# A change to a kernel

A Trainium2 kernel in raw Bass. Each change is traced through the code before it is run; then its result is given, and at the end why.

## The inputs

From the reference program:

~~~python
D_MODEL = 1024
BATCH = 1
SEQ = 1024
DEPTH = 1
DEC_BATCH = 8
DEC_SEQ = 8
PAST_LEN = 4096
PAGE_SIZE = 128
POOL_WINDOWS = (2, 4, 8, 16)
POOL_GROUPS = len(POOL_WINDOWS)
POOL_GROUP_DIM = D_MODEL // 8
POOL_DIM = POOL_GROUPS * POOL_GROUP_DIM
POOL_STATE = max(POOL_WINDOWS) - 1
N_HEADS = 8
QK_NOPE = 64
QK_ROPE = 32
QK_HEAD = QK_NOPE + QK_ROPE
V_HEAD = 64
Q_LORA = 384
KV_LORA = 256
ATTN_DIM = N_HEADS * V_HEAD
ROPE_THETA = 10000.0
SCALE = QK_HEAD ** -0.5
Q_BLOCK = 128
NEG = -1e30
N_BRANCH = 2
OFF_KV = Q_LORA
OFF_KR = OFF_KV + KV_LORA
OFF_POOL = OFF_KR + QK_ROPE
OFF_GATE = OFF_POOL + POOL_DIM
IN_COLS = OFF_GATE + N_BRANCH * D_MODEL
PEER_HEADS = 8
PEER_NKEYS = 128
PEER_EXPERTS = PEER_NKEYS * PEER_NKEYS
PEER_QDIM = 256
PEER_HALF = PEER_QDIM // 2
PEER_TOPK = 16
PEER_BLOCK = 128
EPS = 1e-6
kernel_name = 'pool_mla_peer_hybrid_step'
~~~

The reference program's inputs, by name, type and shape:

~~~text
x_prompt: float32 [1, 1024, 1024]
x_sample: float32 [8, 8, 1024]
cache_ckv: float32 [1, 320, 128, 256]
cache_krope: float32 [1, 320, 128, 32]
state_pool: float32 [1, 8, 15, 512]
page_table: int32 [8, 32]
norm1_w: float32 [1, 1024]
w_in: float32 [1, 1024, 3232]
q_lat_norm_w: float32 [1, 384]
w_q_up: float32 [1, 384, 8, 96]
kv_lat_norm_w: float32 [1, 256]
w_uk: float32 [1, 256, 8, 64]
w_uv: float32 [1, 256, 8, 64]
q_norm_w: float32 [1, 96]
k_norm_w: float32 [1, 96]
w_attn_br: float32 [1, 512, 1024]
pool_lin_w: float32 [1, 4, 128, 128]
pool_scale: float32 [1, 512]
w_pool_br: float32 [1, 512, 1024]
w_out: float32 [1, 1024, 1024]
norm2_w: float32 [1, 1024]
peer_w_q: float32 [1, 1024, 2048]
peer_keys: float32 [1, 8, 2, 128, 128]
peer_u: float32 [1, 16384, 1024]
peer_v: float32 [1, 16384, 1024]
~~~

## The kernel

This version passes the check below. Parts that the changes do not touch are left out, as marked.

~~~python
from contextlib import ExitStack
import concourse.bass as bass
from concourse import mybir
F32 = mybir.dt.float32
U32 = mybir.dt.uint32
I32 = mybir.dt.int32
ALU = mybir.AluOpType
ACT = mybir.ActivationFunctionType
AX = mybir.AxisListType.X
ds = bass.ds
D, SEQ, DB, DQ = 1024, 1024, 8, 8
P = 128
KD = D // P
# ... lines 14 to 16 left out
H, DN, DR, DH = 8, 64, 32, 96
# ... lines 18 to 36 left out
class Arena:
    def __init__(self, tensor):
        self.tensor = tensor
    def at(self, word, parts, *dims):
        n = 1
        for d in dims:
            n *= d
        v = self.tensor[0:parts, word:word + n]
        if len(dims) == 2:
            return v.rearrange("p (a b) -> p a b", a=dims[0])
        if len(dims) == 3:
            return v.rearrange("p (a b c) -> p a b c", a=dims[0], b=dims[1])
        return v
# ... lines 50 to 57 left out
TOP = 52400
# ... lines 59 to 65 left out
def build(nc, I, O):
    with ExitStack() as ctx:
        ar = Arena(ctx.enter_context(nc.sbuf_tensor("arena", [P, TOP], F32)))
# ... lines 69 to 73 left out
        env = dict(nc=nc, I=I, O=O, ar=ar, C=C, const=const, ids=ar.at(LATE, P, N_IDS).bitcast(U32), gates=ar.at(LATE + N_IDS, P, N_IDS))
        for name, shape in (("new_rows", [NS, KL + DR]), ("s_dram", [ROUTES, P, 2 * NK]), ("h_dram", [TOK, D]), ("xn2_dram", [TOK, D]),
                            ("xns_dram", [P, KD, NS]), ("zls_dram", [P, G, NS]), ("qls_dram", [P, 2, H * NS]), ("qrs_dram", [DR, H * NS]),
                            ("kn_dram", [H * DN, SEQ]), ("kr_dram", [H * DR, SEQ]), ("vv_dram", [SEQ, H * DN])):
            env[name] = nc.dram_tensor(name, shape, F32, kind="Internal").ap()
        sem = lambda n: ctx.enter_context(nc.semaphore(n))
        ps = ctx.enter_context(nc.psum_tensor("ps", [P, 8, 512], F32))
        rt = Route(env, sem)
        ex = Experts(env, sem, ps, rt)
# ... lines 83 to 86 left out
        assert ex.end + GROUP_WORDS <= HALO, (ex.end, HALO)
        pr = Prompt(env, ex.end, ex.spare, sem, ps, rt, ex, groups)
        pg = Pages(env, ex.end, sem, ps, base + 8)
        sm = Sample(env, pg.end, ex.end, sem, ps, pg, pr)
        assert sm.end <= HALO, (sm.end, HALO)
        assert sm.last_store() <= route_slot(PT * H)
        block = ctx.enter_context(nc.Block())
        after = groups[1:] + [None]
        @block.sync
        def _(sp):
            pr.sync(Now(sp), groups[0], groups[1])
            main = Main("SP", sp, ex.sync(sp))
# ... lines 99 to 104 left out
        def _(pool):
            main = Main("POOL", pool, ex.pool(pool))
# ... lines 107 to 109 left out
        def _(act):
            pr.scalar(Now(act), groups[0])
            main = Main("ACT", act, ex.scalar(act))
# ... lines 113 to 118 left out
        def _(pe):
            pr.tensor(Now(pe), groups[0])
            main = Main("PE", pe, ex.tensor(pe))
# ... lines 122 to 127 left out
        def _(dve):
            pr.vector(Now(dve), groups[0])
            main = Main("DVE", dve, ex.vector(dve))
# ... lines 131 to 137 left out
def paced(i, tile, tiles, base):
# ... lines 139 to 141 left out
    while True:
# ... lines 143 to 146 left out
        assert rate < 20
class Main:
    def __init__(self, name, eng, program):
        self.name, self.eng, self.program, self.at = name, eng, program, 0
    def to(self, slot):
        while self.at < slot:
            next(self.program)
            self.at += 1
        return self.eng
# ... lines 156 to 161 left out
    def to(self, slot):
        return self.eng
# ... lines 164 to 173 left out
    def at(self, name, part=0.0):
        if self.base is None:
            return 0
        return int(self.begin[name] + part * (self.end[name] - self.begin[name]))
    def after(self, name, more=0):
# ... lines 179 to 181 left out
class Group:
    def __init__(self, i, tile0, tiles, base, rate):
        self.i, self.tile0, self.tiles, self.base = i, tile0, tiles, base
        self.T, self.first, self.last = tiles * P, i == 0, tile0 + tiles == PT
        self.N = self.T + (NS if self.first else 0)
# ... lines 187 to 229 left out
        self.at, self.after = p.at, p.after
# ... lines 231 to 234 left out
class Prompt:
    def __init__(self, env, r0, extra, sem, ps, rt, ex, groups):
        self.nc, self.I, self.O, self.C, self.env, self.ps, self.rt, self.ex, self.groups = (
            env["nc"], env["I"], env["O"], env["C"], env, ps, rt, ex, groups)
        self.ar, self.r0 = env["ar"], r0
        self.halo = self.ar.at(HALO, P, G, PAD)
        self.spread = self.ar.at(SPREAD, P, 6, P)
        w = extra
        def take(*dims):
# ... lines 244 to 248 left out
            return self.ar.at(w - n, P, *dims)
# ... lines 250 to 271 left out
        self.p_in = [sem(f"g_p_in{s}") for s in range(3)]
# ... lines 273 to 280 left out
    def buf(self, word, *dims, parts=P):
        return self.ar.at(self.r0 + word, parts, *dims)
# ... lines 283 to 294 left out
    def cT(self, g):
        return self.buf(11968, 2, g.N)
    def krT(self, g):
        return self.buf(12736, g.N)
    def sq(self, g):
        return self.buf(13120, 4, g.N)
    def rr(self, g, s):
        return self.buf(14656 + 384 * s, g.N)
    def tab(self, g, s):
        return self.buf(15424 + 384 * s, g.N)
    def rot(self, g, s):
        return self.buf(16192 + 384 * s, g.N)
    def zl(self, g):
        return self.buf(15424, G, g.N)
    def raw(self, g):
        return self.buf(16960, 6, g.N)
    def part(self, s):
        return self.buf(19264 + 400 * s, 400)
    def vv(self):
        return self.buf(6144, PT, 512)
    def kT(self, s):
        return self.buf(10240 + 1024 * s, SEQ)
    def pr(self, s):
        return self.buf(12288 + 1024 * s, SEQ)
    def prT(self):
        return self.buf(14336, SEQ)
    def stats(self):
        return self.buf(15360, 16)
    def attn(self, g):
        return self.buf(16960, g.tiles, 512)
    def attnT(self, g):
        return self.buf(18496, 4, g.T)
    def m_ring(self, s):
        return self.buf((3072, 9216)[s], 24, P)
    def sig(self, g, s):
        return self.buf(16960 + 768 * s, 2, g.T)
    def prod(self, g):
        return self.buf(6144, 2, g.T)
    def mixed(self, g):
        return self.buf(12288, KD, g.T)
    def w_out(self, k):
        return self.buf((6912, 7936, 3072, 4096, 5120, 0, 1024, 2048)[k], D)
    def x_row(self, t):
        return self.buf(9216 + D * t, D)
    def xn2(self, t):
        return self.buf(15424 + D * t, D)
    def norm2(self):
        return self.buf(18496, D)
    def xn2T(self, g):
# ... lines 344 to 349 stand in the diff
        return self.buf(9216 + 768 * s, g.tiles, 2, NK)
    def cols(self, g):
        return slice(g.col0, g.col0 + g.T)
    def x_need(self, g):
        return 16 * (g.i + 2)
    def tabs_need(self, g):
        return 32 * (g.i + 2)
    def outs_need(self, g):
        return 16 * (13 + 2 * g.i + (1 if g.last else 0))
    def v_need(self, par, tile):
        return 16 * ((tile + 1 - par) // 2)
    def sync(self, main, g, following):
        if g.first:
            self.begin(main, g)
        self.load_weights(main, g)
        self.keep(main, g)
        self.load_keys(main, g)
        self.load_merge(main, g)
        self.keep_rows(main, g)
        if following is not None:
            self.begin(main, following)
        self.keep_scores(main, g)
    def begin(self, main, g):
        sp = main.to(0 if g.first else self.groups[g.i - 1].at("s1"))
        I, cols = self.I, self.cols(g)
        if g.first:
            sp.dma_start(self.xnT(g)[:, :, 0:g.T], I["xT"][:, :, cols]).then_inc(self.x_in, 16)
            sp.dma_start(self.xnT(g)[:, :, g.T:], I["xT"][:, :, SEQ:SEQ + NS]).then_inc(self.x_in, 16)
            sp.dma_start(self.env["const"][:, 0:CONST_COLS], I["consts"]).then_inc(self.consts_in, 16)
        else:
            sp.wait_ge(self.rows_stored, 32 * g.tile0)
            sp.wait_ge(self.tp_done, g.tile0)
            sp.dma_start(self.xnT(g), I["xT"][:, :, cols]).then_inc(self.x_in, 16)
        for j in range(3):
            self.load_item(sp, g, j)
        for s, name in enumerate(("cos", "sin")):
            sp.dma_start(self.tab(g, s)[:, 0:g.T], I[name][:, cols]).then_inc(self.tabs_in, 16)
            if g.first:
                sp.dma_start(self.tab(g, s)[:, g.T:], I[name][:, SEQ:SEQ + NS]).then_inc(self.tabs_in, 16)
        if g.first:
            sp.dma_start(self.spread[0:H], I["spread"]).then_inc(self.units_in, 16)
            for c in range(G):
                sp.dma_start(self.us4[c][:, :, 0:STATE], I["stateT"][:, c, :, :]).then_inc(self.state_in, 16)
            sp.dma_start(self.wukT[0:DN], I["w_ukT"]).then_inc(self.ukT_in, 16)
    def load_item(self, sp, g, j):
        I = self.I
        src = I["w_front"][j] if j < 11 else I["w_qu"][j - 11] if j < 15 else I[("w_uv", "w_uk", "pool_lin")[j - 15]]
        width = 1024 if j < 11 else 768 if j < 15 else (1024, 1024, 512)[j - 15]
        sp.dma_start(self.slot(j % 3)[:, 0:width], src).then_inc(self.w_in[j % 3], 16)
# ... lines 399 to 408 left out
    def keep(self, main, g):
        O, T = self.O, g.T
        sp = main.to(g.after("q5"))
# ... lines 412 to 415 left out
        if g.first:
# ... lines 417 to 423 left out
        if g.first:
            sp.wait_ge(self.sample_out, 2)
            sp.dma_start(self.env["new_rows"], self.rows[0:NS]).then_inc(self.out_stored, 16)
        sp = main.to(g.after("sq5"))
        sp.wait_ge(self.z_done, 4 * g.i + 4)
        if g.last:
            sp.dma_start(O["poolT"], self.halo[:, :, 1:PAD]).then_inc(self.out_stored, 16)
        if g.first:
            for c in range(G):
                sp.dma_start(O["poolsT"][:, c, :, :], self.us4[c][:, :, DQ:DQ + STATE]).then_inc(self.out_stored, 16)
        for s in range(6):
            sp = main.to(g.after(f"sk{s}", 1))
            sp.wait_ge(self.head_out, 12 * g.i + 7 + s)
            dst = self.env["kn_dram"][s * P:(s + 1) * P, self.cols(g)] if s < 4 else self.env["kr_dram"][(s - 4) * P:(s - 3) * P, self.cols(g)]
            sp.dma_start(dst, self.raw(g)[:, s, 0:g.T]).then_inc(self.k_stored, 16)
        if g.first:
            sp.wait_ge(self.zl_done, 4)
            sp.wait_ge(self.sample_out, 5)
            sp.dma_start(self.env["zls_dram"], self.zls).then_inc(self.out_stored, 16)
            sp.dma_start(self.env["qls_dram"], self.qlat0).then_inc(self.out_stored, 16)
            sp.dma_start(self.env["qrs_dram"], self.qrope0[64:96, :]).then_inc(self.out_stored, 16)
    def load_key(self, sp, g, h):
        n, kT = (g.tile0 + g.tiles) * P, self.kT(h % 2)
        sp.dma_start(kT[0:DN, 0:n], self.env["kn_dram"][h * DN:(h + 1) * DN, 0:n]).then_inc(self.kT_in[h % 2], 16)
        sp.dma_start(kT[64:96, 0:n], self.env["kr_dram"][h * DR:(h + 1) * DR, 0:n]).then_inc(self.kT_in[h % 2], 16)
    def load_keys(self, main, g):
        sp = main.to(g.after("sk5", 2))
        tiles = g.tile0 + g.tiles
        sp.wait_ge(self.k_stored, 96 * (g.i + 1))
        sp.wait_ge(self.out_stored, self.outs_need(g))
        for par in range(2):
            sp.wait_ge(self.v_stored[par], self.v_need(par, tiles))
        sp.wait_ge(self.zl_done, 4 * g.i + 4)
        for h in range(2):
            self.load_key(sp, g, h)
        sp.dma_start(self.vv()[:, 0:tiles, :], self.env["vv_dram"][0:tiles * P, :].rearrange("(t p) c -> p t c", p=P)).then_inc(self.vv_in, 16)
        for h in range(2, H):
            u = (h - 1) * g.tiles
            sp = main.to(g.after(f"a{max(u - 3, 0)}"))
            sp.wait_ge(self.s_done, g.unit0 + u)
            self.load_key(sp, g, h)
    def load_merge(self, main, g):
        I, last = self.I, len(g.units) - 1
        sp = main.to(g.after(f"a{last - 2}"))
        sp.wait_ge(self.s_done, g.unit0 + last + 1)
        sp.dma_start(self.m_ring(0), I["w_merge"][0]).then_inc(self.m_in[0], 16)
        sp = main.to(g.after("a_end"))
        sp.wait_ge(self.pv_done, g.unit0 + last + 1)
        sp.dma_start(self.m_ring(1), I["w_merge"][1]).then_inc(self.m_in[1], 16)
        for k in range(2):
            sp.dma_start(self.w_out(k), I["w_out"][:, k, :]).then_inc(self.wout_in[0], 16)
        for d in range(2, KD):
# ... lines 476 to 481 stand in the diff
            sp.dma_start(self.w_out(k), I["w_out"][:, k, :]).then_inc(self.wout_in[1], 16)
        sp = main.to(g.after("gate7"))
        sp.wait_ge(self.gate_done, KD * g.i + 8)
        for k in range(5, KD):
            sp.dma_start(self.w_out(k), I["w_out"][:, k, :]).then_inc(self.wout_in[2], 16)
        sp = main.to(g.after("branch7"))
        sp.wait_ge(self.branch_done, KD * g.i + 8)
        for t in range(g.tiles):
            sp.dma_start(self.x_row(t), I["x_tok"][(g.tile0 + t) * P:(g.tile0 + t + 1) * P, :]).then_inc(self.res_in, 16)
        sp.dma_start(self.norm2(), I["norm2"]).then_inc(self.res_in, 16)
    def keep_rows(self, main, g):
        env = self.env
        for t in range(g.tiles):
            tile = g.tile0 + t
            dst = slice(tile * P, (tile + 1) * P)
            sp = main.to(g.at(f"tp{t}"))
            sp.wait_ge(self.h_out, tile + 1)
            sp.dma_start(env["h_dram"][dst, :], self.x_row(t)).then_inc(self.rows_stored, 16)
            sp.wait_ge(self.xn2_done, tile + 1)
            sp.dma_start(env["xn2_dram"][dst, :], self.xn2(t)).then_inc(self.rows_stored, 16)
            if t == 0:
                sp.wait_ge(self.h_done, g.tile0 + g.tiles)
                for j in range(2):
                    self.load_peer(sp, g, j)
        self.load_peer(sp, g, 2)
        sp = main.to(g.at("s0"))
        sp.wait_ge(self.rows_stored, 32 * (g.tile0 + g.tiles))
        if g.first:
            for j in range(4):
# ... lines 511 to 523 stand in the diff
            if g.first and h >= 4:
                self.rt.load(sp, h - 4)
            sp = main.to(g.after(f"s{2 * h + 2}" if h + 1 < H else "s_end"))
            sp.wait_ge(self.k_out, 16 * g.i + 2 * h + 2)
            i, m = h % 4, h // 4
            for j in range(4):
                dst = by_unit[g.tile0:g.tile0 + g.tiles, 4 * m + j, 32 * i:32 * i + 32, :].rearrange("t p c -> p t c")
                sp.dma_start(dst, self.score_rows(g, h % 2)[32 * j:32 * j + 32].rearrange("p t s k -> p t (s k)")).then_inc(self.stored[h % 2], 16)
            if h == 3:
                sp = main.to(g.after("s8", 1))
                for b in range(2):
                    sp.wait_ge(self.stored[b], 256 * g.i + 128)
        sp = main.to(g.after("s_end", 1))
        for b in range(2):
            sp.wait_ge(self.stored[b], 256 * (g.i + 1))
    def tensor(self, main, g):
        self.pe_project(main, g)
        self.pe_heads(main, g)
        self.pe_attention(main, g)
        self.pe_merge(main, g)
        self.pe_out(main, g)
        self.pe_scores(main, g)
    def pe_sum(self, pe, g, bank, n, lo, start, stop):
        sq = self.sq(g)
        for k in range(n):
            last = self.nc.tensor.matmul(self.ps[:, bank, 0:g.N], self.C["ones"], sq[:, lo + k, :], start=start and k == 0, stop=stop and k == n - 1)
        last.then_inc(self.ss_done, 1)
    def pe_project(self, main, g):
        t, ps, i, N = self.nc.tensor, self.ps, g.i, g.N
        xnT = self.xnT(g)
        pe = main.to(g.at("sum_x"))
        if g.first:
            pe.wait_ge(self.consts_in, 16)
        need(pe, self.k_out, 16 * i)
        for half in range(2):
            pe.wait_ge(self.sq_done, 4 * i + half + 1)
            self.pe_sum(pe, g, 4, 4, 0, half == 0, half == 1)
        for j in range(11):
            if j == 4:
                pe = main.to(g.at("sum_q"))
                pe.wait_ge(self.sq_done, 4 * i + 3)
                self.pe_sum(pe, g, 5, 3, 0, True, True)
            if j == 7:
                pe = main.to(g.at("sum_kv"))
                pe.wait_ge(self.sq_done, 4 * i + 4)
                pe.wait_ge(self.std_done, 3 * i + 1)
                self.pe_sum(pe, g, 4, 2, 0, True, True)
            pe = main.to(g.at(f"chunk{j}"))
            item = 18 * i + j
            pe.wait_ge(self.w_in[item % 3], 16 * (item // 3 + 1))
# ... lines 574 to 583 left out
    def pe_pick(self, pe, g, u):
# ... lines 585 to 591 left out
        elif u < 6:
            pick, rows = self.C["pick_quad"][:, 4 - 4 * (u - 4):12 - 4 * (u - 4)], P
        elif u < 10:
# ... lines 595 to 598 left out
    def pe_spread(self, main, g, which, name):
        for s in range(6):
# ... lines 601 to 609 left out
            if g.first and which == 0 and s == 0:
                pe.wait_ge(self.units_in, 16)
            self.nc.tensor.matmul(self.ps[:, 6 + s % 2, 0:g.N], self.spread[0:H, s, :], self.rr(g, which)[0:H], start=True, stop=True).then_inc(self.spread_done, 1)
    def pe_heads(self, main, g):
        t, ps, i, N, T = self.nc.tensor, self.ps, g.i, g.N, g.T
        qlat, cT = self.qlat(g), self.cT(g)
        for u in range(6):
# ... lines 617 to 624 left out
            elif 2 <= u < 4:
                pe.wait_ge(self.up_out, 8 * i + u - 1)
            elif u == 4:
                pe.wait_ge(self.kr_out, i + 1)
            elif u == 5:
# ... lines 630 to 638 left out
        for n in range(g.tiles):
# ... lines 640 to 645 left out
            elif n >= 2:
# ... lines 647 to 651 left out
        if g.first:
# ... lines 653 to 658 left out
        for u in range(4):
# ... lines 660 to 664 left out
            elif u >= 2:
# ... lines 666 to 670 left out
            if u == 0:
                pe.wait_ge(self.std_done, 3 * i + 2)
                if g.first:
# ... lines 674 to 679 left out
        for c in range(G):
# ... lines 681 to 685 left out
            elif c >= 2:
# ... lines 687 to 690 left out
        if g.first:
# ... lines 692 to 698 left out
    def pe_attention(self, main, g):
        t, ps, i = self.nc.tensor, self.ps, g.i
        qT, vv, prT = self.qT(g), self.vv(), self.prT()
        n = len(g.units)
        def scores(pe, u):
# ... lines 704 to 706 left out
            if u == 0:
                pe.wait_ge(self.zl_done, 4 * i + 4)
                pe.wait_ge(self.head_out, 12 * i + 12)
                if g.first:
# ... lines 711 to 767 left out
        t, ps, i, T = self.nc.tensor, self.ps, g.i, g.T
        xnT, attnT, zl = self.xnT(g), self.attnT(g), self.zl(g)
        for d in range(KD):
            pe, ring = main.to(g.at(f"gate{d}")), self.m_ring(d % 2)
            if d == 0:
                pe.wait_ge(self.at_out, g.tile0 + g.tiles)
            pe.wait_ge(self.m_in[d % 2], 16 * (4 * i + d // 2 + 1))
            if d >= 2:
                pe.wait_ge(self.sig_done, KD * i + d - 1)
            for a in range(2):
                for k in range(KD):
                    main.to(g.at(f"gate{d}", (a * KD + k) / 16))
                    last = t.matmul(ps[:, 2 + 2 * (d % 2) + a, 0:T], ring[:, a * KD + k, :], xnT[:, k, 0:T], start=k == 0, stop=k == KD - 1)
            last.then_inc(self.gate_done, 1)
            pe = main.to(g.at(f"branch{d}"))
            if d:
                pe.wait_ge(self.mix_done, KD * i + d)
            for a, src in enumerate((attnT, zl)):
                for k in range(4):
                    main.to(g.at(f"branch{d}", (a * 4 + k) / 8))
                    last = t.matmul(ps[:, 6 + a, 0:T], ring[:, 16 + 4 * a + k, :], src[:, k, 0:T], start=k == 0, stop=k == 3)
            last.then_inc(self.branch_done, 1)
    def pe_out(self, main, g):
        t, ps, i, mixed = self.nc.tensor, self.ps, g.i, self.mixed(g)
        for k in range(KD):
            pe = main.to(g.at(f"out{k}"))
            if k == 0:
                pe.wait_ge(self.mix_done, KD * i + KD)
            if k in (0, 2, 5):
                pe.wait_ge(self.wout_in[(0, 0, 1, 1, 1, 2)[k]], (32 if k == 0 else 48) * (i + 1))
            for q in range(g.tiles):
                main.to(g.at(f"out{k}", q / g.tiles))
                for c in range(2):
                    last = t.matmul(ps[:, 2 + 2 * q + c, :], mixed[:, k, q * P:(q + 1) * P], self.w_out(k)[:, c * 512:(c + 1) * 512],
                                    start=k == 0, stop=k == KD - 1)
                if k == KD - 1:
                    last.then_inc(self.h_done, 1)
        for q in range(g.tiles):
            pe = main.to(g.at(f"tp{q}"))
            pe.wait_ge(self.xn2_done, g.tile0 + q + 1)
            for k in range(KD):
                last = t.transpose(ps[:, 2 + 2 * q + k // 4, (k % 4) * P:(k % 4 + 1) * P], self.xn2(q)[:, k * P:(k + 1) * P], self.C["ident"])
            last.then_inc(self.tp_done, 1)
    def pe_scores(self, main, g):
        t, ps, i, T = self.nc.tensor, self.ps, g.i, g.T
        xn2T = self.xn2T(g)
        def keys(pe, j):
            n = 16 * i + j
            pe.wait_ge(self.q_out, n + 1)
# ... lines 817 to 823 stand in the diff
            n = 16 * i + j
            pe = main.to(g.at(f"s{j}"))
            if j == 0:
# ... lines 827 to 836 stand in the diff
        keys(main.to(g.at("s_end")), 2 * H - 1)
    def scalar(self, main, g):
        self.act_project(main, g)
        self.act_heads(main, g)
        self.act_attention(main, g)
        self.act_merge(main, g)
        self.act_out(main, g)
        self.act_scores(main, g)
    def act_project(self, main, g):
        s, ps, i, N = self.nc.scalar, self.ps, g.i, g.N
        xnT, sq, qlat, cT, uP = self.xnT(g), self.sq(g), self.qlat(g), self.cT(g), self.uP(g)
        act = main.to(g.at("sum_x") - 1)
        act.wait_ge(self.x_in, self.x_need(g))
        need(act, self.k_done, 16 * i)
        for half in range(2):
            if half:
                act.wait_ge(self.ss_done, 4 * i + 1)
            s.activation(sq[:, :, :], xnT[:, 4 * half:4 * half + 4, :], ACT.Square).then_inc(self.sq_done, 1)
        act = main.to(g.after("sum_x"))
        act.wait_ge(self.ss_done, 4 * i + 2)
        if g.first:
            act.wait_ge(self.consts_in, 16)
        s.activation(self.rr(g, 0), ps[:, 4, 0:N], ACT.Sqrt, bias=self.C["eps"], scale=1.0 / D).then_inc(self.std_done, 1)
        for j in range(9):
            bank = ps[:, 2 + j % 2, 0:N]
            act = main.to(g.after(f"chunk{j}"))
            act.wait_ge(self.chunk_done, 11 * i + j + 1)
            if j < 3:
                sq_step = s.activation(sq[:, j, :], bank, ACT.Square)
                if j == 2:
                    sq_step.then_inc(self.sq_done, 1)
                s.activation(qlat[:, j, :], bank, ACT.Copy).then_inc(self.chunk_out, 1)
            elif j < 5:
                if j == 3:
                    act.wait_ge(self.ss_done, 4 * i + 3)
                sq_step = s.activation(sq[:, j - 3, :], bank, ACT.Square)
                if j == 4:
                    sq_step.then_inc(self.sq_done, 1)
                s.activation(cT[:, j - 3, :], bank, ACT.Copy).then_inc(self.chunk_out, 1)
            else:
                s.activation(uP[:, j - 5, PAD:], bank, ACT.Copy).then_inc(self.chunk_out, 1)
            if j == 4:
                s.activation(self.rr(g, 1), ps[:, 5, 0:N], ACT.Sqrt, bias=self.C["eps"], scale=1.0 / QL).then_inc(self.std_done, 1)
            if j == 7:
                act.wait_ge(self.ss_done, 4 * i + 4)
                act.wait_ge(self.xn_done, KD * i + KD)
                s.activation(self.rr(g, 0), ps[:, 4, 0:N], ACT.Sqrt, bias=self.C["eps"], scale=1.0 / KL).then_inc(self.std_done, 1)
    def act_heads(self, main, g):
        s, ps, i, N, T = self.nc.scalar, self.ps, g.i, g.N, g.T
        sq, raw = self.sq(g), self.raw(g)
        def square(act, u, src, rows=P):
            if u == 0:
                act.wait_ge(self.ss_done, 4 * i + 4)
            elif u >= 2:
# ... lines 891 to 911 left out
        if g.first:
# ... lines 913 to 933 left out
        if g.first:
# ... lines 935 to 945 left out
        s, ps, i = self.nc.scalar, self.ps, g.i
# ... lines 947 to 952 left out
            width = (g.tile0 + g.units[u][1] + 1) * P
            S = ps[:, 2 + 2 * (u % 2):4 + 2 * (u % 2), :].rearrange("p a b -> p (a b)")
            s.activation(self.pr(u % 2)[:, 0:width], S[:, 0:width], ACT.Exp, bias=st[:, u % 2:u % 2 + 1],
                         accum_out=st[:, 4 + u % 4:5 + u % 4]).then_inc(self.exp_done, 1)
        def copied(u, part):
            blocks = g.tile0 + g.units[u][1] + 1
            lo, hi = 4 * part * P, min(blocks, 4 * part + 4) * P
            act.wait_ge(self.t_done, self.rounds_before[i, u] + part + 1)
            need(act, self.pv_done, g.unit0 + u)
            s.activation(self.prT()[:, lo:hi], ps[:, 6, 0:hi - lo], ACT.Copy).then_inc(self.t_out, 1)
        act = main.to(g.at("a0") + 1)
        exps(0)
        exps(1)
        for u in range(n):
            act = main.to(g.at(f"a{u}") + 1)
            copied(u, 0)
            if g.rounds(u) == 2:
                act = main.to(g.after(f"a{u}"))
                copied(u, 1)
            if u + 2 < n:
                act = main.to(g.after(f"a{u}"))
                exps(u + 2)
        for q in range(g.tiles):
            act = main.to(g.after(f"at{q}"))
            act.wait_ge(self.at_done, g.tile0 + q + 1)
            s.activation(self.attnT(g)[:, :, q * P:(q + 1) * P], ps[:, 2 + q % 2, :].rearrange("p (k t) -> p k t", k=4), ACT.Copy,
                         scale=0.5).then_inc(self.at_out, 1)
    def act_merge(self, main, g):
        s, ps, i, T = self.nc.scalar, self.ps, g.i, g.T
        for d in range(KD):
            act, B = main.to(g.after(f"gate{d}")), 2 + 2 * (d % 2)
            act.wait_ge(self.gate_done, KD * i + d + 1)
            if d >= 2:
                act.wait_ge(self.mix_done, KD * i + d - 1)
            s.activation(self.sig(g, d % 2), ps[:, B:B + 2, 0:T], ACT.Tanh, scale=0.5).then_inc(self.sig_done, 1)
    def act_out(self, main, g):
        s, ps, st = self.nc.scalar, self.ps, self.stats()
        for q in range(g.tiles):
            act, tile = main.to(g.after("out7", q)), g.tile0 + q
            act.wait_ge(self.h_out, tile + 1)
            s.activation(self.xn2(q), self.x_row(q), ACT.Square, accum_out=st[:, 8 + q:9 + q])
            s.drain()
            s.activation(st[:, 12 + q:13 + q], st[:, 8 + q:9 + q], ACT.Sqrt, bias=self.C["eps"], scale=1.0 / D).then_inc(self.root2_done, 1)
        for q in range(g.tiles):
            act, tile = main.to(g.after(f"tp{q}")), g.tile0 + q
            act.wait_ge(self.tp_done, tile + 1)
            s.activation(self.xn2T(g)[:, :, q * P:(q + 1) * P], ps[:, 2 + 2 * q:4 + 2 * q, :].rearrange("p a (b c) -> p (a b) c", b=4),
                         ACT.Copy).then_inc(self.tp_out, 1)
    def act_scores(self, main, g):
# ... lines 1002 to 1014 stand in the diff
        self.dve_attention(main, g)
        self.dve_merge(main, g)
        self.dve_out(main, g)
        self.dve_scores(main, g)
    def rotate(self, g, a, b, out, done):
        v, rot = self.nc.vector, [self.rot(g, s) for s in range(2)]
        v.tensor_tensor(rot[0], a, self.tab(g, 0), ALU.mult)
        v.tensor_tensor(rot[1], b, self.tab(g, 1), ALU.mult)
        v.drain()
        v.tensor_tensor(out, rot[0], rot[1], ALU.add)
        v.drain().then_inc(done, 1)
    def dve_project(self, main, g):
        v, ps, i, N = self.nc.vector, self.ps, g.i, g.N
        xnT, qlat, cT = self.xnT(g), self.qlat(g), self.cT(g)
        mul = ALU.mult
        dve = main.to(g.after("sum_x", 1))
        if g.first:
            dve.wait_ge(self.consts_in, 16)
            v.scalar_tensor_tensor(out=self.C["wqk"], in0=self.C["q_norm"], scalar=DH ** -0.5, in1=self.C["k_norm"], op0=mul, op1=mul)
            v.tensor_scalar(self.C["half_scale"], self.C["pool_scale"], 0.5, None, mul)
            v.memset(self.halo, 0.0)
        dve.wait_ge(self.std_done, 3 * i + 1)
        v.reciprocal(self.rr(g, 0), self.rr(g, 0))
        v.drain()
        for k in range(KD):
            if k == 4:
                dve = main.to(g.after("sum_x", 2))
            v.scalar_tensor_tensor(out=xnT[:, k, :], in0=xnT[:, k, :], scalar=self.C["w1"][:, k:k + 1], in1=self.rr(g, 0), op0=mul,
                                   op1=mul).then_inc(self.xn_done, 1)
        dve = main.to(g.after("chunk5"))
        dve.wait_ge(self.std_done, 3 * i + 2)
        v.reciprocal(self.rr(g, 1), self.rr(g, 1))
        v.drain()
        for k in range(3):
            v.scalar_tensor_tensor(out=qlat[:, k, :], in0=qlat[:, k, :], scalar=self.C["wq_lat"][:, k:k + 1], in1=self.rr(g, 1), op0=mul,
                                   op1=mul).then_inc(self.lat_done, 1)
        dve = main.to(g.after("chunk8"))
        dve.wait_ge(self.std_done, 3 * i + 3)
        v.reciprocal(self.rr(g, 0), self.rr(g, 0))
        v.drain()
        for k in range(2):
            v.scalar_tensor_tensor(out=cT[:, k, :], in0=cT[:, k, :], scalar=self.C["wkv"][:, k:k + 1], in1=self.rr(g, 0), op0=mul,
                                   op1=mul).then_inc(self.lat_done, 1)
        dve = main.to(g.after("chunk10"))
        dve.wait_ge(self.chunk_done, 11 * i + 11)
        dve.wait_ge(self.tabs_in, self.tabs_need(g))
        self.rotate(g, ps[:, 6, 0:N], ps[:, 7, 0:N], self.krT(g), self.kr_out)
    def dve_heads(self, main, g):
        v, ps, i, N = self.nc.vector, self.ps, g.i, g.N
# ... lines 1064 to 1098 left out
    def windows(self, main, g):
        v, i, T, uP, us4, C = self.nc.vector, g.i, g.T, self.uP(g), self.us4, self.C
# ... lines 1101 to 1105 left out
        if g.first:
# ... lines 1107 to 1111 left out
        for c in range(G):
            dve = main.to(g.at(f"k{c}"))
            src, ssrc = uP[:, c, 0:PAD + T], us4[c]
            for lv in range(c + 1):
# ... lines 1116 to 1118 left out
                if g.first:
# ... lines 1120 to 1124 left out
            if g.first:
# ... lines 1126 to 1130 left out
            lo = 2 * PAD if g.first else PAD
# ... lines 1132 to 1135 left out
        v, ps, st, n = self.nc.vector, self.ps, self.stats(), len(g.units)
# ... lines 1137 to 1166 left out
        v, ps, i, T = self.nc.vector, self.ps, g.i, g.T
# ... lines 1168 to 1176 left out
        v, ps, st = self.nc.vector, self.ps, self.stats()
# ... lines 1178 to 1191 left out
    def dve_scores(self, main, g):
        v, ps, i = self.nc.vector, self.ps, g.i
        for j in range(2 * H):
            n, h = 16 * i + j, j // 2
            if g.first and j >= 10 and j % 2 == 0:
                self.rt.find(main.to(0), h - 5)
# ... lines 1198 to 1206 left out
class Route:
    def __init__(self, env, sem):
        self.nc, self.C, self.ids, self.gates, ar = env["nc"], env["C"], env["ids"], env["gates"], env["ar"]
        w = ROUTE_AT
        def take(*dims):
# ... lines 1212 to 1216 left out
            return ar.at(w - n, P, *dims)
# ... lines 1218 to 1221 left out
        self.e2, self.ef, self.ex = take(2, TOPK), take(TOPK), take(TOPK)
        self.negb, self.sm = take(1), take(1)
        assert w <= TOP
# ... lines 1225 to 1229 left out
    def softmax(self, act, u):
        act.wait_ge(self.b_done, u + 1)
        need(act, self.done, u)
        self.nc.scalar.activation(self.ex, self.best, ACT.Exp, bias=self.negb, accum_out=self.sm).then_inc(self.e_done, 1)
# ... lines 1234 to 1258 left out
    def pairs(self):
        v = self.nc.vector
        candf, cand2 = self.cand.rearrange("p a b -> p (a b)"), self.s2.rearrange("p a b -> p (a b)")
        v.tensor_copy(self.topf, self.topi)
        v.max(out=self.best[:, 0:8], in_=candf)
        v.drain()
        v.tensor_scalar(self.topf[:, 0, :], self.topf[:, 0, :], float(NK), None, ALU.mult)
        v.max_index(out=self.pos[:, 0:8], in_max=self.best[:, 0:8], in_values=candf)
        v.match_replace(out=cand2, in_to_replace=self.best[:, 0:8], in_values=candf, imm_value=LOWEST)
        v.tensor_scalar(self.negb, self.best[:, 0:1], -1.0, None, ALU.mult)
        v.drain()
        v.max(out=self.best[:, 8:16], in_=cand2)
        v.drain().then_inc(self.b_done, 1)
        v.max_index(out=self.pos[:, 8:16], in_max=self.best[:, 8:16], in_values=cand2)
        v.drain()
    def experts(self, dve, u):
        v = self.nc.vector
        v.tensor_scalar(self.hilo[:, 0, :], self.pos, 4, None, ALU.logical_shift_right)
        v.tensor_scalar(self.hilo[:, 1, :], self.pos, TOPK - 1, None, ALU.bitwise_and)
        v.drain()
        v.tensor_copy(self.hilof, self.hilo)
        v.drain()
        v.tensor_tensor(self.hit, self.hilof.rearrange("p a b -> p (a b)").unsqueeze(2).to_broadcast([P, 2 * TOPK, TOPK]),
                        self.C["iota16"].unsqueeze(1).to_broadcast([P, 2 * TOPK, TOPK]), ALU.is_equal)
        v.drain()
        h4 = self.hit.rearrange("p (a b) c -> p a b c", a=2)
        v.tensor_tensor(h4, h4, self.topf.unsqueeze(2).to_broadcast([P, 2, TOPK, TOPK]), ALU.mult)
        v.drain()
        v.tensor_reduce(out=self.e2, in_=h4, axis=AX, op=ALU.add)
        v.drain()
        v.tensor_tensor(self.ef, self.e2[:, 0, :], self.e2[:, 1, :], ALU.add)
        v.drain()
        v.tensor_copy(self.ids[:, u * TOPK:(u + 1) * TOPK], self.ef)
        dve.wait_ge(self.e_done, u + 1)
        v.reciprocal(self.sm, self.sm)
        v.drain()
        v.tensor_scalar(self.gates[:, u * TOPK:(u + 1) * TOPK], self.ex, self.sm, None, ALU.mult)
        v.drain().then_inc(self.done, 1)
class Experts:
    XBUF = 5
    def __init__(self, env, sem, ps, rt):
        self.nc, self.I, self.O, self.C, self.env, self.rt, ar = env["nc"], env["I"], env["O"], env["C"], env, rt, env["ar"]
        self.ids, self.gates = env["ids"], env["gates"]
        w = XREP
        def take(*dims):
            nonlocal w
            n = 1
            for d in dims:
                n *= d
            w += n
# ... lines 1309 to 1320 stand in the diff
        self.u_used, self.v_used = sem("i_u_used"), [sem(f"i_v_used{j}") for j in range(4)]
        self.x0_in, self.xt_in, self.x_set, self.h_in = sem("i_x0_in"), sem("i_xt_in"), sem("i_x_set"), [sem(f"i_h_in{b}") for b in range(2)]
        self.act_in, self.tanh_done, self.diag_done, self.collected = (sem("i_" + n) for n in ("act_in", "tanh", "diag", "collected"))
        self.stored = [sem(f"i_stored{b}") for b in range(2)]
        self.v_count, at, self.tile_counts = [], [0] * 4, []
        for q in range(NU):
            at[q % self.width(q)] += 1
            self.v_count.append(at[q % self.width(q)])
            if q % 128 == 127 or q == NU - 1:
                self.tile_counts.append(tuple(at))
    @staticmethod
    def width(k):
        return 4 if k < PT * 128 else 2
    @classmethod
    def place(cls, k):
        w = cls.width(k)
        t, c, r = k // 128, k % 128 // 16, k % 16
        n, per = 16 // w, TOPK * w // 16
        return t, c // per, r // n, c % per * n + r % n
    @classmethod
    def column(cls, t, m, j, s):
        return (t * 8 + m * (4 if t < PT else 2) + j) * TOPK + s
    def gather(self, ring, slot, col, table, done):
        self.nc.gpsimd.indirect_dma_start(out=ring[:, slot, :], out_offset=None, in_=self.I[table],
                                          in_offset=bass.IndirectOffsetOnAxis(ap=self.ids[:, col:col + 1], axis=0)).then_inc(done[slot], 16)
    def pool(self, pool):
        for k in range(SLOTS):
            if k < NU:
                col = self.column(*self.place(k))
                if col % TOPK == 0:
                    pool.wait_ge(self.rt.done, col // TOPK + 1)
                need(pool, self.u_used, k - RING + 1)
                self.gather(self.u_ring, k % RING, col, "peer_u", self.u_in)
            q = k - LAG
            if 0 <= q < NU:
                if q >= RING:
                    pool.wait_ge(self.v_used[(q - RING) % self.width(q - RING)], self.v_count[q - RING])
                w = self.width(q)
                t, r = q // 128, q % 128 // w
                self.gather(self.v_ring, q % RING, self.column(t, r // TOPK, q % w, r % TOPK), "peer_v", self.v_in)
            yield
    def sync(self, sp):
        self.rt.load(sp, 4)
        for k in range(SLOTS):
            if k < NU and k % TOPK == 4 and 5 <= k // TOPK + 5 < ROUTES:
                self.rt.load(sp, k // TOPK + 5)
            t, r = divmod(k, 128)
            if r == 80 and t < PT:
                rows = P if t + 1 < PT else NS
# ... lines 1370 to 1416 left out
    def scalar(self, act):
        self.rt.softmax(act, 3)
        for k in range(SLOTS):
            if k == 6:
                self.rt.softmax(act, 4)
            if k < NU:
                u, s = divmod(k, TOPK)
                if s == 15 and u + 5 < ROUTES:
                    self.rt.softmax(act, u + 5)
# ... lines 1426 to 1479 left out
    def vector(self, dve):
        rt = self.rt
        rt.find(dve, 3)
        for k in range(SLOTS):
# ... lines 1484 to 1490 left out
            if k == 6:
                rt.find(dve, 4)
            if u + 5 < ROUTES:
                if s == 8:
                    rt.top_eight(dve, u + 5)
                if s == 10:
                    rt.top_sixteen()
                if s == 12:
                    rt.pairs()
                if s == 15:
                    rt.experts(dve, u + 5)
# ... lines 1502 to 1506 left out
class Pages:
    PPB = NPAGES + 1
    def __init__(self, env, w, sem, ps, first):
        self.nc, self.I, self.C, self.env, self.first, ar = env["nc"], env["I"], env["C"], env, first, env["ar"]
        def take(parts, *dims):
# ... lines 1512 to 1516 left out
            return ar.at(w - n, parts, *dims)
# ... lines 1518 to 1533 left out
        assert s0 + P + NS <= 512
# ... lines 1535 to 1541 left out
    def group(self, gi):
        b, g = divmod(gi, GROUPS)
        return b, g, gi % 3, GP + (g == GROUPS - 1), b * Pages.PPB + g * GP, self.first + b * (GROUPS * PAGE_SLOTS + 2) + g * PAGE_SLOTS
# ... lines 1545 to 1566 left out
    def sync(self, main):
        sp = main.to(self.first - 6)
# ... lines 1569 to 1579 left out
    def clear(self, main, prompt):
        g, pool = self.nc.gpsimd, main.to(self.first - 6)
# ... lines 1582 to 1595 left out
    def transposes(self, pe, j, at, par):
# ... lines 1597 to 1602 left out
        elif j == GP:
            last = t.transpose(self.tp[0:DR, KL:KL + P], src[:, KL + 1:PGW], self.C["ident"])
        last.then_inc(self.t_done, 1)
    def keys(self, pe, j, n, at, gi, b):
# ... lines 1607 to 1622 left out
        elif j == GP:
# ... lines 1624 to 1647 left out
    def tensor(self, main):
        main.to(self.first).wait_ge(self.loaded, 48 + 16 * GP)
        last = DB * GROUPS
# ... lines 1651 to 1670 left out
    def copy_page(self, act, j, at, par):
# ... lines 1672 to 1675 left out
        last = s.activation(self.cTp[:, j % 2, 0:wide], self.tp[:, 0:wide], ACT.Copy)
# ... lines 1677 to 1679 left out
        elif j == GP:
# ... lines 1681 to 1710 left out
        last = DB * GROUPS
# ... lines 1712 to 1793 left out
    def vector(self, main):
        main.to(self.first)
        self.start_batch()
        last = DB * GROUPS
# ... lines 1798 to 1816 left out
class Sample:
    def __init__(self, env, w, over, sem, ps, pg, pr):
        self.nc, self.I, self.C, self.env, self.pg, ar = env["nc"], env["I"], env["C"], env, pg, env["ar"]
        def take(*dims):
# ... lines 1821 to 1825 left out
            return ar.at(w - n, P, *dims)
        self.wout = take(KD, D)
        first = w - KD * D
        self.ring = [ar.at(first + s * 24 * P, P, 24, P) for s in range(2)]
# ... lines 1830 to 1836 left out
        self.xn2T, self.qb, self.out = take(KD, NS), take(2, NS), take(2, 2 * NK)
        assert w <= pg.over, (w, pg.over)
        self.latT = pg.latT
        self.AT = pg.group(DB * GROUPS + 1)[5] + 6
        self.ps = ps
        self.uv_in, self.x_in, self.wout_in = sem("s_uv_in"), sem("s_x_in"), sem("s_wout_in")
        self.res_in, self.p_in = sem("s_res_in"), [sem(f"s_p_in{s}") for s in range(2)]
# ... lines 1844 to 1852 left out
    def sync(self, main):
        env = self.env
        sp = main.to(self.AT - 12)
# ... lines 1856 to 1859 left out
        sp = main.to(self.AT)
# ... lines 1861 to 1864 left out
        for s in range(2):
            sp.dma_start(self.pring[s], self.I["w_peer"][s]).then_inc(self.p_in[s], 16)
# ... lines 1867 to 1870 left out
        sp = main.to(self.AT + 6 + 4 * KD - 4)
        sp.wait_ge(self.branch_done, self.m0 + KD)
        sp.dma_start(self.wout, self.I["w_out"]).then_inc(self.wout_in, 16)
        sp = main.to(self.AT + 6 + 4 * KD + 12)
# ... lines 1875 to 1878 left out
        for h in range(H):
            sp = main.to(self.AT + 24 + 4 * KD + 4 * h + 4)
            if h + 1 < H:
                for s in range(2):
                    sp.wait_ge(self.k_done, self.s0 + 2 * h + s + 1)
                    sp.dma_start(self.pring[s], self.I["w_peer"][2 * h + 2 + s]).then_inc(self.p_in[s], 16)
# ... lines 1885 to 1891 left out
    def tensor(self, main):
        t, ps = self.nc.tensor, self.ps
# ... lines 1894 to 1932 left out
        for h in range(H):
            for s in range(2):
                pe = main.to(self.AT + 24 + 4 * KD + 4 * h + 2 * s)
                pe.wait_ge(self.p_in[s], 16 * (h + 1))
                if h:
                    pe.wait_ge(self.q_out, self.s0 + 2 * h + s - 1)
                for k in range(KD):
                    last = t.matmul(ps[:, 6 + s, 0:NS], self.pring[s][:, k, :], self.xn2T[:, k, :], start=k == 0, stop=k == KD - 1)
# ... lines 1941 to 1945 left out
                t.matmul(ps[0:NS, 2 + h % 2, s * P:(s + 1) * P], self.qb[:, s, :], self.pring[s][:, 8, :], start=True, stop=True).then_inc(self.k_done, 1)
    def scalar(self, main):
        s, ps = self.nc.scalar, self.ps
# ... lines 1949 to 1964 left out
        s.activation(self.xn2T.rearrange("p a b -> p (a b)"), ps[:, 4, :], ACT.Copy).then_inc(self.t_out, 1)
        for h in range(H):
            for i in range(2):
# ... lines 1968 to 1971 left out
                s.activation(self.qb[:, i, :], ps[:, 6 + i, 0:NS], ACT.Copy).then_inc(self.q_out, 1)
    def vector(self, main):
        v, ps = self.nc.vector, self.ps
# ... lines 1975 to 2019 left out
def kernel(**inp):
# ... lines 2021 to 2054 left out
    arrays = {
# ... lines 2056 to 2062 left out
        "w_merge": merge_w, "w_out": chunked(A["w_out"][0]), "norm2": np.tile(A["norm2_w"], (P, 1)), "w_peer": peer_w,
# ... lines 2064 to 2082 left out
~~~

## The check

Each version is built for the chip and then run in the instruction-level simulator with its race detector on. The run must end, and the outputs must be finite and agree with the reference within bounds. A version can fail by a data race, a semaphore race, a deadlock, NaN or inf, wrong values, a read of memory that it has not written, or a refusal by the build. The simulator fills memory that was never written with NaN and refuses most reads of bytes that still belong to an earlier tile.

## Change 1, to the kernel above

~~~diff
--- before.py
+++ after.py
@@ -344,6 +344,11 @@
         return self.buf(3072, KD, g.T)
     def p_ring(self, s):
         return self.buf((12288, 13440, 18496)[s], 9, P)
+    def p_item(self, g, j):
+        if not g.first or j < 3:
+            return self.p_ring(j % 3)
+        word = self.ex.u_at + 1152 * (j - 3) if j < 8 else self.ex.spare + 1152 * (j - 8)
+        return self.ar.at(word, P, 9, P)
     def qb(self, g, s):
         return self.buf(14592 + 384 * s, g.T)
     def score_rows(self, g, s):
@@ -476,6 +481,9 @@
             sp = main.to(g.after(f"branch{d - 2}"))
             sp.wait_ge(self.branch_done, KD * g.i + d - 1)
             sp.dma_start(self.m_ring(d % 2), I["w_merge"][d]).then_inc(self.m_in[d % 2], 16)
+            if g.first:
+                for j in range(3 * d - 3, min(3 * d, 2 * H)):
+                    self.load_peer(sp, g, j)
         sp = main.to(g.after("branch6"))
         sp.wait_ge(self.branch_done, KD * g.i + 7)
         for k in range(2, 5):
@@ -511,13 +519,13 @@
                 for i in range(4):
                     sp.dma_start(self.ex.xrep[j][32 * i:32 * i + 32, :], env["xn2_dram"][32 * j:32 * j + 32, :]).then_inc(self.ex.x0_in, 16)
     def load_peer(self, sp, g, j):
-        sp.dma_start(self.p_ring(j % 3), self.I["w_peer"][j]).then_inc(self.p_in[j % 3], 16)
+        sp.dma_start(self.p_item(g, j), self.I["w_peer"][j]).then_inc(self.p_in[j % 3], 16)
     def keep_scores(self, main, g):
         by_unit = self.env["s_dram"][0:PT * 8].rearrange("(t u) p c -> t u p c", u=8)
         for h in range(H):
             for s in range(2):
                 j = 2 * h + s + 3
-                if j < 2 * H:
+                if j < 2 * H and not g.first:
                     sp = main.to(g.after(f"s{j - 2}"))
                     sp.wait_ge(self.k_done, 16 * g.i + j - 2)
                     self.load_peer(sp, g, j)
@@ -817,7 +825,7 @@
             if j >= 2:
                 pe.wait_ge(self.k_out, n - 1)
             for q in range(g.tiles):
-                last = t.matmul(ps[:, 4 + j % 2, q * P:(q + 1) * P], self.qb(g, j % 2)[:, q * P:(q + 1) * P], self.p_ring(j % 3)[:, 8, :],
+                last = t.matmul(ps[:, 4 + j % 2, q * P:(q + 1) * P], self.qb(g, j % 2)[:, q * P:(q + 1) * P], self.p_item(g, j)[:, 8, :],
                                 start=True, stop=True)
             last.then_inc(self.k_done, 1)
         for j in range(2 * H):
@@ -827,10 +835,14 @@
                 pe.wait_ge(self.tp_out, g.tile0 + g.tiles)
             if j >= 2:
                 pe.wait_ge(self.q_out, n - 1)
-            pe.wait_ge(self.p_in[j % 3], 16 * ((6, 5, 5)[j % 3] * i + j // 3 + 1))
+            if not g.first or j < 3:
+                pe.wait_ge(self.p_in[j % 3], 16 * ((6, 5, 5)[j % 3] * i + j // 3 + 1))
+            elif j == 3:
+                for r in range(3):
+                    pe.wait_ge(self.p_in[r], 16 * (6, 5, 5)[r])
             for k in range(KD):
                 pe = main.to(g.at(f"s{j}", k / (KD + 1)))
-                last = t.matmul(ps[:, 2 + j % 2, 0:T], self.p_ring(j % 3)[:, k, :], xn2T[:, k, :], start=k == 0, stop=k == KD - 1)
+                last = t.matmul(ps[:, 2 + j % 2, 0:T], self.p_item(g, j)[:, k, :], xn2T[:, k, :], start=k == 0, stop=k == KD - 1)
             last.then_inc(self.q_done, 1)
             if j:
                 keys(main.to(g.at(f"s{j}", KD / (KD + 1))), j - 1)
@@ -1002,13 +1014,13 @@
         s, ps, i, T = self.nc.scalar, self.ps, g.i, g.T
         for j in range(2 * H):
             n = 16 * i + j
-            if g.first and j >= 10 and j % 2 == 0:
-                self.rt.softmax(main.to(0), j // 2 - 5)
             act = main.to(g.after(f"s{j}") - 1)
             act.wait_ge(self.q_done, n + 1)
             if j >= 2:
                 act.wait_ge(self.k_done, n - 1)
             s.activation(self.qb(g, j % 2), ps[:, 2 + j % 2, 0:T], ACT.Copy).then_inc(self.q_out, 1)
+            if g.first and j >= 11 and j % 2:
+                self.rt.softmax(main.to(0), j // 2 - 5)
     def vector(self, main, g):
         self.dve_project(main, g)
         self.dve_heads(main, g)
@@ -1309,12 +1321,14 @@
             return ar.at(w - n, P, *dims)
         self.xrep = [take(D) for _ in range(self.XBUF)]
         self.xt = take(D)
+        self.u_at = w
         self.u_ring = take(RING, D)
         self.spare = w
         self.v_ring = take(RING, D)
         self.diag = take(DIAGS, 16, 32)
         self.h = [take(D) for _ in range(2)]
         self.a, self.a2, self.th, self.wt = take(2, 16), take(16), take(16), take(16)
+        assert self.spare + 8 * 9 * P <= w
         self.end = w
         self.acc = ps[:, 0:2, :]
         self.u_in, self.v_in = [sem(f"i_u_in{j}") for j in range(RING)], [sem(f"i_v_in{j}") for j in range(RING)]
~~~

### Trace

**Step 1. The hunks in order.**
- `p_item(g, j)` is new. For the first group, items 3..7 go to `ex.u_at + 1152*(j-3)` and items 8..15 to `ex.spare + 1152*(j-8)`. All other items stay in `p_ring(j % 3)`.
- `load_merge` gains first-group loads of items `3d-3 .. min(3d,16)-1` for each d from 2.
- `load_peer` writes `p_item`, still incrementing `p_in[j % 3]`.
- `keep_scores` drops the first group's loads of items 3..15, together with their `k_done` waits.
- The `keys` matmul reads `p_item(g, j)[:, 8, :]`.
- `pe_scores` keeps the old `p_in` wait for first-group j<3, has a full wait at j=3 and none after it. Its matmul reads `p_item`.
- `act_scores` moves `rt.softmax(0..2)` from before the copies of j=10, 12, 14 to after those of j=11, 13, 15.
- `Experts` records `u_at` and asserts `spare + 8*9*P <= w`.

**Step 2. Load trips.** At d=2 the range is (3,6), so items 3, 4, 5. At d=3 it is 6, 7, 8. At d=4 it is 9, 10, 11. At d=5 it is 12, 13, 14. At d=6 the range is (15,16), so item 15. At d=7, range(18,16) is empty. Items 0 and 1 are still loaded in `keep_rows` at t=0, and item 2 after its loop. Each of the 16 items is loaded once. `p_in[0]` serves 0, 3, 6, 9, 12, 15 and ends at 96. `p_in[1]` and `p_in[2]` serve five each and end at 80. The factors `(6, 5, 5)` for the next group therefore still hold.

**Step 3. Regions in width.** Items 3..7 take 5·1152 = 5760 words from `u_at`. Items 8..15 take 9216 words from `spare`, and the new assert covers these. The value of RING is left out. If `u_ring` were shorter than 5760 words, item 7 would meet item 8's start; that cannot be settled from the printed lines. No SBUF growth occurs.

**Step 4. Are earlier tenants of `ex.spare` dead?** `Prompt` takes buffers from `extra = ex.spare`; the exact list is left out. Visible sample stores from `rows`, `us4`, `zls`, `qlat0` and `qrope0` increment `out_stored`. SP passes `sp.wait_ge(self.out_stored, self.outs_need(g))`, 16·13 for the first group, in `load_keys`, before any new load. The zls and qls stores also follow `zl_done` and `sample_out` 5. For the visible tenants the suspicion closes there.

**Step 5. Can the gathers overwrite items still in use?** Pool's first u gather waits `rt.done >= 1`. Unit 0 is found by DVE in `rt.find(main.to(0), h - 5)` at j=10, placed after the trip for j=9. The body of that trip is left out, but `k_out` for it follows `k_done` 10, so the PE has finished items 3..7. For `place(k)` with w=4, k=4, 8 and 12 give columns 16, 32 and 48, needing done 2, 3 and 4. Unit 3 is found only in `ex.vector`, after all of `pr.vector(groups[0])`. LAG is left out, but any v gather at k>=12 follows the last score copy. With a smaller LAG, v gathers at k<12 begin in slot 0, whose items 8 and part of 9 have by then been read if done is 1 or more. Nothing adverse is shown here.

**Step 6. Does the softmax move deadlock?** DVE in `find(0)` has given `k_out` 10 and needs `e_done` 1, which ACT now issues after j=11. ACT j=11 needs `q_done` 12 and `k_done` 10. The PE at s11 needs `q_out` 10, already given by ACT's j=9. Keys 9 needs `k_out` 8, and keys 10 needs 9. All are met without the blocked DVE step. `softmax(0)` waits `b_done` 1, which `pairs` raises before `experts` waits for `e_done`. For j=13, `k_done` 12 comes from keys 11, which needs `k_out` 10, and DVE holds 12 when blocked in `find(1)`. At j=15, keys 13 needs `k_out` 12 and DVE holds 14. No cycle.

**Step 7. Which increments meet the PE's first peer waits?** At j=0 the kept line is `pe.wait_ge(self.p_in[j % 3], 16 * ((6, 5, 5)[j % 3] * i + j // 3 + 1))`. With i=0 it waits for `p_in[0] >= 16`. In the old version item 0 was the first load on `p_in[0]`, and item 3 was issued only after `k_done` 1, hence after this wait. Now item 3 is issued at branch0, item 6 at branch1, item 9 at branch2, item 12 at branch3 and item 15 at branch4, all on `p_in[0]`. Item 0 is issued later, after `h_done`. Up to 80 can be reached before item 0 adds anything. So 16 can be met without item 0.

**Step 8. Does another wait repair that order?** The PE at j=0 also waits `tp_out`. That comes from the transposes and ACT copies, and none of those waits on `p_in`. SP issues item 0 after `h_out`, `xn2_done` and `h_done`, and nothing makes the PE wait for its completion. The full wait `16 * (6, 5, 5)[r]` sits under `elif j == 3`, after the matmuls for items 0, 1 and 2. The case is the same for j=1 (`p_in[1] >= 16`, with items 4, 7, 10, 13 earlier) and j=2 (`p_in[2] >= 16`, with 5, 8, 11, 14 earlier).

The Trainium skill's DMA page says two DMAs in flight on one semaphore can fill each other's count, that only the full sum proves landing, and that DMAs are not FIFO per issuing engine. SP issues items 0, 1 and 2 after the others, so issue order does not help. On every schedule the wait can be met without item 0.

**Step 9. The consequence at the reads.** The matmul for j=0 reads `p_item(g, 0)`, that is `p_ring(0)` at buf 12288, while item 0's DMA may still be writing it. This is an unordered write and read of the same SBUF bytes. Those bytes were earlier `mixed`, so what would be read is stale finite data rather than never-written memory. Wrong scores could follow, but only later.

**Step 10. Remaining places.** In the first group items 3..15 have separate places, so the removed `k_done` waits guard no reuse. From j=3 the totals 96, 80 and 80 cover every item. In the second group items 0..2 return to `p_ring` with waits 16·(6+1), 16·(5+1) and 16·(5+1). Loads there are again one at a time per semaphore, since `not g.first` keeps the `k_done` waits. Those counts close.

**Step 11. Weighing.** The fault is certain: first-group waits for items 0..2 keep a threshold of 16, although later-numbered items now increment those semaphores first. The wait comes before the matmul, so the ambiguous semaphore wait is met first. The data race on `p_ring(0)` is its direct result and the nearest alternative report. The forecast is a semaphore race.

Verdict before the run: it fails with a semaphore race (chance of passing: 4 in 100).

### Result

The version failed with a data race.

~~~text
RaceCondition: Single-core race (core 0)
READ(arena) without proper synchronization with prior op WRITE(arena) that updates g_p_in0 to 96, but this READ only waited on g_p_in0 >= 80. The prior op is SDMA packets on HWDGE queue of SP (qSPDynamicHW) engines 0,1,2,3,4,5,6,7,8,9,10,11,12,13,14,15 (#103 on engine 0).
Prior Instruction I-209 :  SP DMACopy wait:S[f_h]>=2 out=[dt.float32@arena_set+38480:[[52400, 128], [1, 1152]]] in=[dt.float32@in_w_peer_set:[[1152, 128], [1, 1152]]] queue=qSPDynamicHW mode=Copy oob_is_err=True cce_op=AluOpType.bypass single_packet=False ant_dge_precooked=True  update:S[g_p_in0]+=16
Current Instruction I-18206 :  PE Matmult wait:S[g_p_in0]>=16 out=[dt.float32@ps_set+1024:[[4096, 128], [1, 256]]] in=[dt.float32@arena_set+29264:[[52400, 128], [1, 256]], dt.float32@arena_set+38480:[[52400, 128], [1, 128]]] start_tensor_calc=True stop_tensor_calc=False tile_size=(128, 128) tile_position=(0, 0) 
~~~

## Trying a fix

Steps 7 to 9 found this fault. I-18206 waits only `g_p_in0` >= 16, while I-209, item 0's load to +38480, raises it to 96. The five early items account for 80. The repair needs the full totals before `j == 0`, covering items 1 and 2 too.

~~~diff
--- before.py
+++ after.py
@@ -836,7 +836,7 @@
             if j >= 2:
                 pe.wait_ge(self.q_out, n - 1)
-            if not g.first or j < 3:
+            if not g.first:
                 pe.wait_ge(self.p_in[j % 3], 16 * ((6, 5, 5)[j % 3] * i + j // 3 + 1))
-            elif j == 3:
+            elif j == 0:
                 for r in range(3):
                     pe.wait_ge(self.p_in[r], 16 * (6, 5, 5)[r])
~~~

At `j == 0` the PE now waits for 96, 80 and 80, every first-group load, so no partial sum can pass. SP issues item 2 before its `s0` waits and needs only earlier transposes and DVE work, so no cycle appears. Later-group increments follow PE waits through `h_done`. The remaining risk is a fault the first stop hid: an unprinted tenant of `ex.spare` or `u_ring`, or the moved softmax. The printed orders make that less likely than a pass. Chance of passing: 85 in 100.

The patched version passed the check.

The run confirms that full totals at `j == 0` remove the race in the simulator; the patched version was not run on a chip. It is a cure. Item 0's matmul now also waits for items 1 and 2, whose waits could stand at j=1 and j=2, so that overlap is given up. "The repair needs the full totals" is too strong, since separate semaphores would also serve. "needs only earlier transposes and DVE work" is false: SP waits `h_out`, `xn2_done` and `h_done`, the last from `pe_out`, and no transpose.

## Why change 1 failed

The deciding rule, from the message, is that a read must be ordered after the write whose bytes it reads, here by a wait that covers the write's own increment. The Trainium skill's DMA page agrees: other DMAs' completions can fill a shared count. In the first kernel item 0 came first on its semaphore, and item 3 waited for `k_done` 1. A chip could read the old `mixed` bytes in place of item 0's weights, although timing may hide it.

The trace in hindsight. Steps 7 to 9 found the real cause, including the bytes and the 80 reached before item 0. Step 11 chose the wrong kind. It said "the wait comes before the matmul, so the ambiguous semaphore wait is met first", assuming without a check that the wait is ambiguous.

The message says that the read had already waited on `g_p_in0` >= 80, which the five early items account for. All these loads are issued by SP alone, on one queue and in a fixed program order. Item 0's load brings `g_p_in0` to 96, and the checker reports that the read's wait does not cover it. Step 9 had already named that unordered write and read of `p_ring(0)`, yet step 11 ranked it as the nearest alternative.

Step 5 has a smaller slip. A ring slot is 1024 words and item 8 is 1152, so slot 0 of `v_ring` holds only part of item 8 and nothing of item 9. Its conclusion for slot 0 stands.

No second fault showed once the waits were mended. The patched version keeps every place and load of the change, so its pass also bears out the trace's findings on the reused areas and the softmax move, as far as the simulator tests them.

To carry over. When loads sharing a semaphore are moved ahead of an earlier-numbered one, recount the value at which each load itself arrives and compare it with the reader's threshold. Check also that any increment the wait does not count is ordered after the wait or after the increments it counts, since a later load in flight can otherwise fill the count. If the reader's earlier waits already cover the increments that meet the threshold, expect the report at the unprotected read.
